# A change to a kernel

A Trainium2 kernel in raw Bass. Each change is traced through the code before it is run; then its result is given, and at the end why.

## The inputs

From the reference program:

~~~python
D_MODEL = 1024
BATCH = 1
SEQ = 256
DEPTH = 2
D_MIX = D_MODEL
HEAD_DIM = 64
A_HEADS = 6
A_DIM = A_HEADS * HEAD_DIM
IDX_HEADS = 4
IDX_DIM = 64
TOPK_MAX = 256
Q_BLOCK = 128
B_HEADS = 6
B_DK = 64
B_DV = 64
B_DIM = B_HEADS * B_DV
HGRN_CHUNK = 64
C_GROUPS = 4
C_DIM = D_MIX - A_DIM - B_DIM
C_GROUP_DIM = C_DIM // C_GROUPS
C_CHUNK = 128
ROPE_THETA = 10000.0
F_DENSE = 2816
N_EXPERTS = 8
TOP_K = 2
F_EXPERT = 3584
N_DENSE = (DEPTH + 1) // 2
N_MOE = DEPTH // 2
EPS = 1e-6
IN_WIDTHS = (A_DIM, HEAD_DIM, HEAD_DIM, IDX_HEADS * IDX_DIM, IDX_DIM, IDX_HEADS, B_HEADS * B_DK, B_HEADS * B_DK, B_HEADS * B_DV, B_HEADS * B_DV, 2 * C_DIM)
IN_DIM = sum(IN_WIDTHS)
N_HEADS = 16
HEAD_DIM_2 = D_MODEL // N_HEADS
HD = N_HEADS * HEAD_DIM_2
ROT_DIM = HEAD_DIM_2 // 4
ROPE_THETA_2 = 500000.0
N_KV_GROUPS = 2
HEADS_PER_GROUP = N_HEADS // N_KV_GROUPS
CMP_LEN = 32
CMP_STRIDE = 16
CMP_HIDDEN = 256
SLC_LEN = 64
SLC_TOPK = 16
WIN = 512
D_FF = 2816
CONV_W = 3
RMS_EPS = 1e-6
def setup_inputs(seed=0):
    out = dict(first_inputs(seed))
    for name, value in second_inputs(seed + 1).items():
        if name != "x":
            out[name + "_2"] = value
    return out
def setup_inputs(seed=0):
    import zlib
    import numpy as np
    out = dict(_drawn_inputs(seed))
    spreads = {}
    factors = {'hgrn_out_norm': 5.776,
     'gmlp_vnorm_g': 6.969,
     'gmlp_vnorm_b': 5.397,
     'gmlp_b_s': 8.0,
     'a_norm_2': 4.771,
     'a_b_f_2': 2.905,
     'a_q_gain_2': 8.0,
     'a_k_gain_2': 7.431,
     'kv_norm_2': 8.0,
     'kc_pe_2': 8.0,
     'vc_pe_2': 62.87,
     'kc_gain_2': 22.422,
     'ks_gain_2': 8.0,
     'kw_gain_2': 8.0,
     'b_norm_2': 8.0,
     'b_b_gate_2': 47.689,
     'b_q_gain_2': 8.0,
     'f_norm_2': 2.732,
     'f_conv_b_2': 5.722}
    for name, (base, spread) in spreads.items():
        noise = np.random.default_rng([zlib.crc32(name.encode()), seed]).standard_normal(out[name].shape)
        drawn = base * np.exp(spread * noise) if base else spread * noise
        out[name] = __import__('jax').numpy.asarray(drawn.astype(out[name].dtype))
    for name, factor in factors.items():
        out[name] = (out[name] * factor).astype(out[name].dtype)
    return out
~~~

## The kernel

This version passes the check below. Parts that the changes do not touch are left out, as marked.

~~~python
from contextlib import ExitStack, contextmanager
import numpy as np
import concourse.bass as bass
from concourse import mybir
F32 = mybir.dt.float32
F32R = mybir.dt.float32r
I32 = mybir.dt.int32
U32 = mybir.dt.uint32
ALU = mybir.AluOpType
ACT = mybir.ActivationFunctionType
AX = mybir.AxisListType
P = 128
D = 1024
KC = D // P
T = 256
TB = T // P
HD = 64
EPS = 1e-6
NEG = -1e30
GONE = -3e38
# ... lines 21 to 25 left out
IN_DIM = 2884
F_DENSE = 2816
N_EXPERTS, F_EXPERT = 8, 3584
HEADS2 = 16
FA_DIM = 3 * D + HEADS2
N_CMP = 15
KV_DIM = 768
NSA_DIM = D + 3 * HEADS2
MOE_SLOTS = 6 * N_EXPERTS * F_EXPERT // 512
FG = 512
NT = FG // P
# ... lines 37 to 42 left out
C_ID = 0
# ... lines 44 to 84 left out
        self.parts, self.nth, self.first, self.last, self._at = [], [], [], [], []
        n = 0
        for kind, nh, W, turn in parts:
# ... lines 88 to 112 left out
    def got(self, sem, k=1):
        self.waited[sem] = self.waited.get(sem, 0) + k
        return self._value(self.waited[sem], sem)
    def sent(self, sem, k=1):
        self.signalled[sem] = self.signalled.get(sem, 0) + k
        return self._value(self.signalled[sem], sem)
    @contextmanager
    def loop(self, n, rates):
        before = (dict(self.waited), dict(self.signalled))
# ... lines 122 to 130 left out
def build(nc, a, consts, out):
    with ExitStack() as ctx:
        def semaphore(name):
            return ctx.enter_context(nc.semaphore(name))
# ... lines 135 to 157 left out
        gain_free = semaphore("gain_free")
# ... lines 159 to 163 left out
        cmp_free = semaphore("cmp_free")
        w_used = semaphore("w_used")
# ... lines 166 to 171 left out
        x_ready = semaphore("x_ready")
# ... lines 173 to 177 left out
        heads_tr = semaphore("heads_tr")
# ... lines 179 to 207 left out
        conv_tr = semaphore("conv_tr")
        conv_sb = semaphore("conv_sb")
        raw_tr = semaphore("raw_tr")
# ... lines 211 to 217 stand in the diff
        bgate_added = semaphore("bgate_added")
        gates_sig = semaphore("gates_sig")
        lin_evac = semaphore("lin_evac")
        rows_ready = semaphore("rows_ready")
# ... lines 222 to 230 left out
        heads_ready = semaphore("heads_ready")
# ... lines 232 to 244 left out
        dup_ready = semaphore("dup_ready")
        blk_lo = semaphore("blk_lo")
        cmp_out = semaphore("cmp_out")
        kc_normed = semaphore("kc_normed")
        dve_step = semaphore("dve_step")
# ... lines 250 to 253 left out
        ld_cmp = semaphore("ld_cmp")
        ld_gain = semaphore("ld_gain")
# ... lines 256 to 260 left out
        def sb(name, shape, dt=F32):
# ... lines 262 to 266 left out
        xT_hi = sb("xT_hi", [P, KC, T], F32R)
        xT_lo = sb("xT_lo", [P, KC, T], F32R)
        aT_hi = sb("aT_hi", [P, NT, T], F32R)
        aT_lo = sb("aT_lo", [P, NT, T], F32R)
        X = sb("X", [P, TB, D])
        Zf = sb("Z", [P, TB * FA_DIM])
        mix = sb("mix", [P, TB, D])
# ... lines 274 to 277 left out
        ps = ctx.enter_context(nc.psum_tensor("ps", [P, 8, 512], F32))
        ident = const[:, C_ID:C_ID + P]
        ones = const[:, C_M01 + P:C_M01 + 2 * P]
        def zrows(width):
            return Zf[:, 0:TB * width].rearrange("p (b n) -> p b n", b=TB)
        acc = Zf[:, 0:2048].rearrange("p (b n) -> p b n", b=TB)
        H = Zf[:, 2048:4096].rearrange("p (b n) -> p b n", b=TB)
# ... lines 285 to 298 left out
        rstd = sm(2)
        stat_a = sm(32)
        stat_b = sm(32)
        rowmax, negmax, rowsum, rinv = (sm(16, i=4) for _ in range(4))
        cos1, sin1 = sm(64, b=2), sm(64, b=2)
        cos2, sin2 = sm(16, b=2), sm(16, b=2)
        cosc, sinc = sm(8), sm(8)
# ... lines 306 to 327 left out
        ar = Cut(arena)
        mod = ar(3 * D, m=3)
        a1 = ar.at
        attP = ar(1024)
# ... lines 332 to 337 left out
        attP_b = ar(1024)
        idx_rel = ar(1024)
# ... lines 340 to 342 left out
        ar.at = a1
        h_QK = ar(1536)
        h_W = ar(1536, i=2)
        ar.at = a1 + 6144
# ... lines 347 to 357 left out
        ar.at = a1 + 3072
# ... lines 359 to 362 left out
        ar.at = 0
        kvT = ar(4 * T, n=4)
        kv_v = ar(512, b=2)
        kcT = ar(32, g=2)
        vcr = ar(128, rows=N_CMP, g=2)
        b2 = ar.at
        attP2 = ar(1024)
        attT2 = ar(1024)
        qa, ka = ar(TB * HEADS2 * 66, b=2), ar(TB * HEADS2 * 66, b=2)
        attP2b, attT2b = ar(1024), ar(1024)
# ... lines 373 to 380 stand in the diff
        convT = ar(44 * 4)
        conv_rows = ar(512, j=4)
# ... lines 383 to 408 stand in the diff
        both = [("heads", 4, 66, None)] * 2
        four = [("full", 4, (b + 1) * P, "only") for b in range(TB)]
        fa = Attention(both + both + four + both + four + both + four + four, count)
# ... lines 412 to 414 left out
        def twice(x, shape):
            return x.unsqueeze(2).to_broadcast(shape)
# ... lines 417 to 425 left out
        ar.at = a1
# ... lines 427 to 443 left out
        ksg, kwg, kcg = lp[:, 144:208], lp[:, 208:272], lp[:, 272:336]
        bgate = lp[:, 336:384]
        nqg = lp[:, 384:448]
        plan = []
        def rows(w, c0, nk, f0, nf):
# ... lines 449 to 457 left out
        def linears():
# ... lines 459 to 467 left out
            for n in "kv":
                w = a[f"{n}c_w1_2"]
                s[f"{n}c"] = [(8, 256, rows(w, 0, 8, 0, 256)), (8, 256, rows(w, 8, 8, 0, 256))]
            s["nsa_in"] = linear_slots(a["b_w_in_2"][0], NSA_DIM)
            s["nsa_out"] = linear_slots(a["b_w_out_2"][0], D)
            return s
# ... lines 474 to 480 stand in the diff
        def first_slot(i):
            return max(0, 6 * i - 2)
        def gate_slot(g):
            return max(0, 3 * g - 1)
        LEN, BASE = [], {}
# ... lines 486 to 495 left out
        def _(sp):
# ... lines 497 to 499 left out
            def load(src, nk, nf):
                nonlocal n
                r = n % RAW
                if n >= RAW:
                    sp.wait_ge(w_used, n - RAW + 1)
                dst = raw[:, r, 0:nk * nf].rearrange("p (k f) -> p k f", k=nk)
                sp.dma_start(dst, src).then_inc(raw_full[r], 16)
                n += 1
# ... lines 508 to 556 left out
        def _(pool):
            counts = Counts(pool)
            got, sent = counts.got, counts.sent
            def load(dst, src, sem, **how):
                pool.dma_start(dst, src, **how).then_inc(sem, 16)
# ... lines 562 to 567 left out
            def gain_row(src):
                pool.wait_ge(gain_free, got(gain_free))
                load(gain, src.partition_broadcast(P), ld_gain)
# ... lines 571 to 606 left out
            gain_row(a["a_norm_2"][0])
            def conv_params(l):
                pool.wait_ge(conv_free, got(conv_free))
                load(conv_rows[0:44, 0:3, :], a["f_conv_w_2"][l].rearrange("j (t p) -> t j p", p=P), ld_conv)
                load(conv_rows[0:44, 3, :], a["f_conv_b_2"][l].rearrange("(t p) -> t p", p=P), ld_conv)
# ... lines 612 to 623 stand in the diff
            counts = Counts(act)
            got, sent = counts.got, counts.sent
            n, stop = [0], [ROUTED]
            def split():
# ... lines 628 to 630 left out
                if k >= HI:
                    act.wait_ge(w_used, k - HI + 1)
                act.activation(w_hi[:, k % HI, 0:LEN[k]], raw[:, r, 0:LEN[k]], ACT.Copy).then_inc(w_hi_ready, 1)
                n[0] += 1
            def upto(k):
                while n[0] <= min(k, stop[0] - 1):
                    split()
            def linear(name):
                upto(BASE[name] + len(SL[name]) - 1 + HI - 1)
            def experts(to, base):
                def silu(i, k):
                    act.wait_ge(w_used, k + 1)
# ... lines 643 to 645 left out
                def act_high():
                    act.wait_ge(to.act_tr, got(to.act_tr))
                    act.activation(aT_hi[:, :, 0:P], ps[:, 2, :].rearrange("p (j t) -> p j t", j=NT),
                                   ACT.Copy).then_inc(to.act_hi, 1)
                def gathered_high(e):
                    x0 = e % 2 * P
                    act.wait_ge(to.gathered, got(to.gathered))
                    for k in range(2):
                        act.activation(xT_hi[:, 4 * k:4 * k + 4, x0:x0 + P],
                                       ps[:, 6 + k, :].rearrange("p (c t) -> p c t", c=4),
                                       ACT.Copy).then_inc(to.xg_hi_ready, 1)
                def back_columns():
                    act.wait_ge(to.back_tr, got(to.back_tr))
                    act.activation(backT, ps[:, 3, 0:T], ACT.Copy).then_inc(to.back_sb, 1)
                def expert_rows(k):
                    act.wait_ge(w_used, k + 1)
                    act.activation(e_out.rearrange("p (k n) -> p k n", k=2), ps[:, 4:6, :],
                                   ACT.Copy).then_inc(to.out_sb, 1)
# ... lines 664 to 679 left out
                upto(base + first_slot(len(GROUPS) - 1) + 5 + HI - 1)
                act_high()
# ... lines 682 to 693 stand in the diff
                    act.activation(H[:, b, :], src[:, b, :], ACT.Square, accum_out=sumsq[:, b:b + 1]).then_inc(sumsq_ready, 1)
            def root(x, times=1):
                for _ in range(times):
                    act.wait_ge(root_in, got(root_in))
                    act.activation(x, x, ACT.Sqrt).then_inc(root_out, 1)
            def norm():
                act.wait_ge(x_ready, got(x_ready))
                square_sums(X)
                root(rstd)
                to_columns()
            def attend(at, bufs, Ts, places_of, heads=()):
                heads = iter(heads)
                def exps(i):
                    _, nh, W = at.parts[i]
# ... lines 708 to 714 left out
                def copies(i):
                    kind, nh, W = at.parts[i]
# ... lines 717 to 730 left out
                def out_high(i):
                    act.wait_ge(att_out, at.scored(i))
                    o = at.outs(i) - 1
                    hi, _ = places_of(i)
# ... lines 735 to 744 left out
            def copy_heads(dst, banks, rows_):
                act.wait_ge(heads_tr, got(heads_tr))
                for k, (bank, w) in enumerate(banks):
                    act.activation(dst[0:rows_, 512 * k:512 * k + w], ps[0:rows_, bank, 0:w], ACT.Copy).then_inc(heads_sb, 1)
# ... lines 749 to 843 left out
            act.wait_ge(x_ready, got(x_ready))
# ... lines 845 to 849 left out
            for s in (sinc, cosc):
                act.activation(s[0:N_CMP, :], s[0:N_CMP, :], ACT.Sin).then_inc(sines, 1)
# ... lines 852 to 854 left out
            act.activation(stat_b, stat_b, ACT.Exp, scale=-1.0).then_inc(lf_exp, 1)
            act.wait_ge(lf_exp, sent(lf_exp))
            act.wait_ge(lf_one, got(lf_one))
            act.activation(stat_b, stat_b, ACT.Ln).then_inc(lf_ln, 1)
# ... lines 859 to 862 left out
            def conv_layer(name):
                act.wait_ge(conv_tr, got(conv_tr))
                act.activation(convT, ps[:, 7, 0:176], ACT.Copy).then_inc(conv_sb, 1)
                norm()
                dense(name, True)
# ... lines 868 to 899 stand in the diff
        @block.tensor
        def _(pe):
# ... lines 902 to 908 left out
                return [w[:, k % of, 0:LEN[k]].rearrange("p (k f) -> p k f", k=nk)
                        for w, of in ((w_hi, HI), (w_lo, RAW))]
            def three(out_, lh, ll, rh, rl, start, stop):
# ... lines 912 to 918 stand in the diff
                while i < len(slots):
                    nk, nf, _ = slots[i]
                    per = KC // nk
                    if gi >= 2:
                        pe.wait_ge(lin_evac, got(lin_evac))
                    for part in range(per):
                        hi, lo = slot(nk)
                        for k in range(nk):
                            c = part * nk + k
                            for b in range(blocks):
                                if cond:
                                    xh, xl = (x[:, c // 2, c % 2 * P:c % 2 * P + P] for x in (xT_hi, xT_lo))
                                else:
                                    xh, xl = (x[:, c, b * P:(b + 1) * P] for x in (xT_hi, xT_lo))
# ... lines 933 to 947 stand in the diff
            def attend(at, bufs, Ts, ops):
                def transposed(i):
                    kind, nh, W = at.parts[i]
# ... lines 951 to 970 left out
                def scores(i):
                    q, k, _, heads = ops[i]
                    _, nh, W = at.parts[i]
# ... lines 974 to 982 left out
                def sums(i):
                    v = ops[i][2]
                    _, nh, W = at.parts[i]
# ... lines 986 to 1012 left out
            def dense():
                def hidden(g, m):
                    hi, lo = slot(KC)
# ... lines 1016 to 1119 left out
            for l in range(2):
# ... lines 1121 to 1132 left out
                for b in range(TB):
                    W = (b + 1) * P
# ... lines 1135 to 1161 left out
                def products(level):
                    W = h_W[:, level % 2, :]
# ... lines 1164 to 1251 left out
            pe.wait_ge(heads_ready, got(heads_ready))
# ... lines 1253 to 1264 left out
            def conv_layer(l):
                pe.wait_ge(ld_conv, 32 * (l + 1))
                for j in range(4):
                    last = pe.transpose(ps[:, 7, j * 44:(j + 1) * 44], conv_rows[0:44, j, :], ident[0:44, 0:44])
                last.then_inc(conv_tr, 1)
                pe.wait_ge(conv_sb, got(conv_sb))
                to_columns(H)
                dense()
# ... lines 1273 to 1325 stand in the diff
            def nsa_blocks(hb, copied):
                g = hb // 2
                qT = nqT[hb % 2]
# ... lines 1329 to 1342 left out
        def _(dve):
# ... lines 1344 to 1347 left out
            def split():
                k = n[0]
                dve.wait_ge(w_hi_ready, got(w_hi_ready))
                dve.tensor_tensor(w_lo[:, k % RAW, 0:LEN[k]], raw[:, k % RAW, 0:LEN[k]],
                                  w_hi[:, k % HI, 0:LEN[k]].bitcast(F32), ALU.subtract).then_inc(w_lo_ready, 1)
                n[0] += 1
            def upto(k):
                while n[0] <= min(k, stop[0] - 1):
                    split()
            def step(ins):
                ins.then_inc(dve_step, 1)
                dve.wait_ge(dve_step, sent(dve_step))
            def tt(o, x, y, op):
                step(dve.tensor_tensor(o, x, y, op))
            def ts(o, x, s1, op0, s2=None, op1=None):
                if op1 is None:
                    step(dve.tensor_scalar(o, x, s1, None, op0))
                else:
# ... lines 1366 to 1372 stand in the diff
                    nk, nf, _ = slots[i]
                    per = KC // nk
# ... lines 1375 to 1394 stand in the diff
                dve.wait_ge(sumsq_ready, got(sumsq_ready, 2))
                gains[0] += 16
                dve.wait_ge(ld_gain, gains[0])
                inv_root(rstd, sumsq, D)
                scale = gain
                if adaptive:
                    stt(mod[:, 1, :], mod[:, 1, :], 1.0, gain, ALU.add, ALU.mult)
                    scale = mod[:, 1, :]
                for b in range(TB):
                    stt(H[:, b, :], X[:, b, :], rstd[:, b:b + 1], scale, ALU.mult, ALU.mult)
                    if adaptive:
                        tt(H[:, b, :], H[:, b, :], mod[:, 0, :], ALU.add)
# ... lines 1407 to 1414 stand in the diff
                    dve.wait_ge(lin_evac, sent(lin_evac))
                return evac
            def into_residual(gate):
                def evac(gi, bank, f, nf):
# ... lines 1419 to 1424 left out
                    beat().then_inc(lin_evac, 1)
                    dve.wait_ge(lin_evac, sent(lin_evac))
                return evac
            mods = [0]
            def ada(name):
# ... lines 1430 to 1432 left out
                cb = condT.unsqueeze(2).to_broadcast([P, KC, P])
                dve.tensor_tensor(xT_lo[:, 0:4, :].rearrange("p a (b m) -> p (a b) m", b=2), cb, xT_hi[:, 0:4, :].rearrange("p a (b m) -> p (a b) m", b=2).bitcast(F32), ALU.subtract).then_inc(cond_cols, 1)
# ... lines 1435 to 1438 left out
                def evac(gi, bank, f, nf):
                    dve.tensor_tensor(flat[:, f:f + nf], flat[:, f:f + nf], ps[:, bank, 0:nf], ALU.add).then_inc(lin_evac, 1)
                    dve.wait_ge(lin_evac, sent(lin_evac))
                linear(name, evac)
            def beat():
                return dve.tensor_copy(tick[:, 1:2], tick[:, 0:1])
# ... lines 1445 to 1457 left out
            def rope(x, nh, half, cos, sin, tmp, rows_=P):
                x1, x2 = x[:, :, 0:half], x[:, :, half:2 * half]
                cb = cos.unsqueeze(1).to_broadcast([rows_, nh, half])
                sb_ = sin.unsqueeze(1).to_broadcast([rows_, nh, half])
                t = [m[:, 0:nh * half].rearrange("p (h d) -> p h d", h=nh) for m in tmp]
                for o, x_, y in ((t[0], x1, cb), (t[1], x2, sb_), (t[2], x2, cb), (t[3], x1, sb_)):
                    dve.tensor_tensor(o, x_, y, ALU.mult).then_inc(dve_step, 1)
                dve.wait_ge(dve_step, sent(dve_step, 4))
                tt(x1, t[0], t[1], ALU.subtract)
                tt(x2, t[2], t[3], ALU.add)
            def attend(at, bufs, places_of, ops):
                def maxima(i):
                    _, nh, W = at.parts[i]
# ... lines 1471 to 1475 left out
                    for h in range(nh):
                        dve.tensor_tensor_reduce(
                            out=bufs[s % 3][:, h * 256:h * 256 + W],
                            in0=ps[:, 4 * (1 - s % 2) + h % 2, (h // 2) * 256:(h // 2) * 256 + W], in1=mask,
                            scale=HD ** -0.5, scalar=GONE, op0=ALU.add, op1=ALU.max,
# ... lines 1481 to 1625 left out
            def head_norm(dst, src, nh, g, rows_=P, sq=None):
                x = src
                t = sq[0:rows_, 0:nh * HD].rearrange("p (h d) -> p h d", h=nh)
                tt(t, x, x, ALU.mult)
                step(dve.tensor_reduce(stat_a[0:rows_, 0:nh], t, AX.X, ALU.add))
                inv_root(stat_a[0:rows_, 0:nh], stat_a[0:rows_, 0:nh], HD)
                tt(dst, x, stat_a[0:rows_, 0:nh].unsqueeze(2).to_broadcast([rows_, nh, HD]), ALU.mult)
                tt(dst, dst, g[0:rows_, :].unsqueeze(1).to_broadcast([rows_, nh, HD]), ALU.mult)
# ... lines 1634 to 1647 left out
            for l in range(2):
                ada(f"ada{l}0")
                beat().then_inc(x_ready, 1)
# ... lines 1651 to 1657 stand in the diff
                             cos1[:, b, :], sin1[:, b, :], rope_t)
                for i, col in enumerate((AK, IK)):
                    step(dve.tensor_copy(k_twice[:, i], twice(z[:, :, col:col + HD], [P, TB, 2, HD])))
                dve.tensor_scalar(iw_half, z[:, :, IW:IW + IDX_HEADS], IDX_HEADS ** -0.5, None, ALU.mult).then_inc(heads_ready, 1)
                dve.wait_ge(heads_ready, sent(heads_ready))
                for b in range(TB):
                    W = (b + 1) * P
# ... lines 1665 to 1854 left out
                beat().then_inc(gain_free, 1)
                dve.wait_ge(gain_free, sent(gain_free))
            beat().then_inc(x_ready, 1)
            dve.wait_ge(x_ready, sent(x_ready))
            dve.wait_ge(sumsq_ready, got(sumsq_ready, 2))
            gains[0] += 16
            dve.wait_ge(ld_gain, gains[0])
# ... lines 1862 to 1864 left out
            beat().then_inc(gain_free, 1)
            dve.wait_ge(gain_free, sent(gain_free))
# ... lines 1867 to 1871 left out
            for b in range(TB):
                angles(posf[:, b:b + 1], inv2, 8, sin2[:, b, :], cos2[:, b, :])
            angles(posf[0:N_CMP, 2:3], inv2[0:N_CMP, :], 8, sinc[0:N_CMP, :], cosc[0:N_CMP, :])
            beat().then_inc(angles_ready, 1)
            dve.wait_ge(angles_ready, sent(angles_ready))
            beat().then_inc(x_ready, 1)
# ... lines 1878 to 1884 stand in the diff
            log_sigmoid(fa_logf, fa_logf, lf_t)
            beat().then_inc(fa_logf_ready, 1)
            dve.wait_ge(fa_logf_ready, sent(fa_logf_ready))
            for src0, dst, g in ((0, qa, qg), (D, ka, kg)):
# ... lines 1889 to 1903 left out
            beat().then_inc(heads_ready, 1)
            dve.wait_ge(heads_ready, sent(heads_ready))
# ... lines 1906 to 1911 left out
            beat().then_inc(gain_free, 1)
            dve.wait_ge(gain_free, sent(gain_free))
            linear("fa_out", into_residual(False))
            def conv_layer(name):
                beat().then_inc(x_ready, 1)
                dve.wait_ge(x_ready, sent(x_ready))
# ... lines 1918 to 1922 left out
                beat().then_inc(gain_free, 1)
                dve.wait_ge(gain_free, sent(gain_free))
            conv_layer("conv0")
            beat().then_inc(cmp_free, 1)
# ... lines 1927 to 1996 stand in the diff
            def gates_of(b, hb, kind):
                return z[:, b, D + kind * HEADS2 + 4 * hb:D + kind * HEADS2 + 4 * hb + 4]
# ... lines 1999 to 2010 left out
            beat().then_inc(gain_free, 1)
            dve.wait_ge(gain_free, sent(gain_free))
# ... lines 2013 to 2037 left out
~~~

## The check

Each version is built for the chip and then run in the instruction-level simulator with its race detector on. The run must end, and the outputs must be finite and agree with the reference within bounds. A version can fail by a data race, a semaphore race, a deadlock, NaN or inf, wrong values, a read of memory that it has not written, or a refusal by the build. The simulator fills memory that was never written with NaN and refuses most reads of bytes that still belong to an earlier tile.

## Change 1, to the kernel above

~~~diff
--- before.py
+++ after.py
@@ -211,7 +211,6 @@
         raw_sb = semaphore("raw_sb")
         blk_ready = semaphore("blk_ready")
         blk_hi = semaphore("blk_hi")
-        hid_done = semaphore("hid_done")
         hid_sb = semaphore("hid_sb")
         kc_tr = semaphore("kc_tr")
         kc_sb = semaphore("kc_sb")
@@ -373,8 +372,8 @@
         fa_sq = ar(1024)
         qTb, kTb = ([Zf[:, b * FA_DIM + 1024 * i:b * FA_DIM + 1024 * (i + 1)] for i in range(2)] for b in range(2))
         ar.at = b2 + 2048
-        nq_sq = ar(1024)
-        nrope = [ar(256) for _ in range(4)]
+        attP2d = ar(1024)
+        ar(1024)
         nqT = [ar(512), ar(512)]
         attP2c, attT2c = ar(1024), ar(1024)
         ar.at = b2
@@ -383,26 +382,32 @@
         cgate = ar(1024)
         cval = ar(1024)
         ar.at = b2
-        rawdup = ar(512, b=2)
-        rawT = ar(512)
-        pe_rows = ar(128, rows=16)
-        peT = ar(16)
-        blk32 = ar(480, l=16)
-        hidT = ar(60, c=2)
-        w2c = ar(256)
+        rawdup = [ar(512, b=2) for _ in range(2)]
+        rawT = [ar(512) for _ in range(2)]
+        pe_rows = [ar(128, rows=16) for _ in range(2)]
+        peT = [ar(16) for _ in range(2)]
+        blk32 = [ar(480, l=16) for _ in range(2)]
+        hidT = [ar(60, c=2) for _ in range(2)]
+        w2c = [ar(128) for _ in range(2)]
         kc_n = ar(128, rows=N_CMP, g=2)
         kc_t = ar(128, rows=N_CMP, g=2)
-        kv_sq = ar(512)
+        kv_sq = ar(512, i=2, b=2, h=2)
         crope = [ar(16, rows=N_CMP) for _ in range(4)]
-        krope = [ar(32) for _ in range(4)]
+        krope = [ar(32, b=2, h=2) for _ in range(4)]
         ks_twice = ar(1024, i=2, b=2, g=2, s=2)
         kc_twice = ar(256, rows=N_CMP, g=2, s=2)
+        nrope = [ar(256, b=2, h=HEADS2) for _ in range(4)]
+        zk = Zf[:, 0:TB * KV_DIM].rearrange("p (b n) -> p b n", b=TB)
+        zn = Zf[:, TB * KV_DIM:TB * (KV_DIM + NSA_DIM)].rearrange("p (b n) -> p b n", b=TB)
+        gain_n = Zf[:, 5120:6144]
+        blk_hl = [[x[:, 2 * i:2 * i + 2, :].rearrange("p a t -> p (a t)")[:, 0:480] for x in (aT_hi, aT_lo)]
+                  for i in range(2)]
         def pairs_of(bank):
             return ps[:, bank:bank + 2, :].rearrange("p k n -> p (k n)")[:, 0:768]
         def halves(x, level):
             v = x.rearrange("p (n two m) -> p n two m", two=2, m=1 << level)
             return v[:, :, 0, :], v[:, :, 1, :]
-        att_bufs, fa_bufs, nsa_bufs = (attP, idx_rel, attP_b), (attP2, fa_sq, attP2b), (attP2, nq_sq, attP2c)
+        att_bufs, fa_bufs, nsa_bufs = (attP, idx_rel, attP_b), (attP2, fa_sq, attP2b), (attP2, attP2d, attP2c)
         att_T, fa_T, nsa_T = (attT, attT_b), (attT2, attT2b), (attT2, attT2c)
         count = {"all": 0, "scored": 0, "outs": 0}
         dsa = [Attention([("full", nh, (b + 1) * P, "only") for b in range(TB) for nh in (4, 2)], count) for _ in range(2)]
@@ -474,7 +479,7 @@
         SL = linears()
         N_GROUPS = F_DENSE // DG
         ORDER = ["ada00", "in0", "out0", "ada01", "ffn0", "ada10", "in1", "out1", "ada11", "over", "moe",
-                 "fa_in", "fa_out", "conv0", "kv", "kc", "vc", "nsa_in", "nsa_out", "conv1"]
+                 "fa_in", "fa_out", "conv0", "kv", "nsa_in", "kc", "vc", "nsa_out", "conv1"]
         E_GROUPS = F_EXPERT // FG
         GROUPS = [(e, g) for e in range(N_EXPERTS) for g in range(E_GROUPS)]
         LAST = len(GROUPS) - 1
@@ -612,12 +617,12 @@
                 gain_row(a["f_norm_2"][l])
             conv_params(0)
             gain_row(a["kv_norm_2"])
-            for n in "kv":
-                pool.wait_ge(cmp_free, got(cmp_free))
-                load(pe_rows, a[f"{n}c_pe_2"].rearrange("(l s) d -> l (s d)", s=2), ld_cmp)
-                load(w2c[:, 0:128].rearrange("p (c n) -> p c n", c=2),
+            load(gain_n, a["b_norm_2"][0].partition_broadcast(P), ld_gain)
+            pool.wait_ge(cmp_free, got(cmp_free))
+            for i, n in enumerate("kv"):
+                load(pe_rows[i], a[f"{n}c_pe_2"].rearrange("(l s) d -> l (s d)", s=2), ld_cmp)
+                load(w2c[i].rearrange("p (c n) -> p c n", c=2),
                      a[f"{n}c_w2_2"].rearrange("(c p) n -> p c n", p=P), ld_cmp)
-            gain_row(a["b_norm_2"][0])
             conv_params(1)
         @block.scalar
         def _(act):
@@ -682,12 +687,12 @@
                 k = base + MOE_SLOTS - 1
                 upto(k + HI - 1)
                 expert_rows(k)
-            def to_columns(first=0):
+            def to_columns(first=0, bank=0):
                 for k in range(first // 2, 4):
                     c = max(first, 2 * k)
                     act.wait_ge(tr_psum, got(tr_psum))
                     act.activation(xT_hi[:, c:2 * k + 2, :],
-                                   ps[:, k, :].rearrange("p (k t) -> p k t", k=2)[:, c - 2 * k:2, :],
+                                   ps[:, bank + k, :].rearrange("p (k t) -> p k t", k=2)[:, c - 2 * k:2, :],
                                    ACT.Copy).then_inc(xT_hi_ready, 1)
             def square_sums(src):
                 for b in range(TB):
@@ -868,32 +873,31 @@
             conv_layer("conv0")
             norm()
             linear("kv")
-            root(stat_a[:, 0:2], 4)
-            copy_heads(kvT.rearrange("p n t -> p (n t)"), [(0, 512), (1, 512)], P)
-            for n_ in "kv":
+            to_columns(bank=4)
+            root(stat_a[:, 0:8])
+            for i in range(2):
                 act.wait_ge(raw_tr, got(raw_tr))
-                act.activation(rawT, ps[:, 2, :], ACT.Copy).then_inc(raw_sb, 1)
-                act.activation(peT, ps[:, 3, 0:16], ACT.Copy).then_inc(raw_sb, 1)
+                act.activation(rawT[i], ps[:, 4 + i, :], ACT.Copy).then_inc(raw_sb, 1)
+                act.activation(peT[i], ps[:, 7, 16 * i:16 * i + 16], ACT.Copy).then_inc(raw_sb, 1)
+            copy_heads(kvT.rearrange("p n t -> p (n t)"), [(4, 512), (5, 512)], P)
+            for i in range(2):
                 act.wait_ge(blk_ready, got(blk_ready))
-                act.activation(xT_hi[:, 0:2, :].rearrange("p a t -> p (a t)")[:, 0:480],
-                                         blk32.rearrange("p l n -> p (l n)"), ACT.Copy).then_inc(blk_hi, 1)
-                linear(f"{n_}c")
-                act.wait_ge(hid_done, got(hid_done))
-                for c in range(2):
-                    ins = act.activation(hidT[:, c, :], ps[:, 4 + c, 0:2 * N_CMP], ACT.Gelu_apprx_tanh)
-                ins.then_inc(hid_sb, 1)
-                if n_ == "k":
-                    root(stat_a[0:N_CMP, 0:2])
-                    act.wait_ge(kc_tr, got(kc_tr))
-                    act.activation(kcT[:, :, 0:N_CMP],
-                                             ps[:, 7, 0:32].rearrange("p (g n) -> p g n", g=2)[:, :, 0:N_CMP],
-                                             ACT.Copy).then_inc(kc_sb, 1)
-            norm()
+                act.activation(blk_hl[i][0], blk32[i].rearrange("p l n -> p (l n)"), ACT.Copy).then_inc(blk_hi, 1)
             linear("nsa_in")
             act.wait_ge(bgate_added, got(bgate_added))
-            z = zrows(NSA_DIM)
-            act.activation(z[:, :, D:NSA_DIM], z[:, :, D:NSA_DIM], ACT.Sigmoid).then_inc(gates_sig, 1)
-            root(stat_a[:, 0:16], 2)
+            act.activation(zn[:, :, D:NSA_DIM], zn[:, :, D:NSA_DIM], ACT.Sigmoid).then_inc(gates_sig, 1)
+            linear("kc")
+            root(stat_a)
+            for i in range(2):
+                act.wait_ge(w_used, BASE["kc"] + 2 * i + 2)
+                for c in range(2):
+                    ins = act.activation(hidT[i][:, c, :], ps[:, (6, 4)[i] + c, 0:2 * N_CMP], ACT.Gelu_apprx_tanh)
+                ins.then_inc(hid_sb, 1)
+            linear("vc")
+            root(stat_b[0:N_CMP, 0:2])
+            act.wait_ge(kc_tr, got(kc_tr))
+            act.activation(kcT[:, :, 0:N_CMP], ps[:, 1, 0:32].rearrange("p (g n) -> p g n", g=2)[:, :, 0:N_CMP],
+                           ACT.Copy).then_inc(kc_sb, 1)
             attend(nsa, nsa_bufs, nsa_T, nsa_places, [(nqT[0], None), (nqT[1], None), (nqT[0], 7), (nqT[1], 14)])
             linear("nsa_out")
             conv_layer("conv1")
@@ -912,7 +916,7 @@
                 pe.matmul(out_, lh, rh, start=start, stop=False)
                 pe.matmul(out_, lh, rl, start=False, stop=False)
                 return pe.matmul(out_, ll, rh, start=False, stop=stop)
-            def linear(name, blocks=TB, cond=False):
+            def linear(name, blocks=TB, cond=False, between={}):
                 f = gi = 0
                 slots = SL[name]
                 i = 0
@@ -933,15 +937,17 @@
                                 last = three(ps[:, 2 * (gi % 2) + b, 0:nf], xh, xl, hi[:, k, :], lo[:, k, :],
                                              c == 0, c == KC - 1)
                         last.then_inc(w_used, 1)
+                    if gi in between:
+                        between[gi]()
                     i += per
                     gi += 1
                 got(lin_evac, min(2, gi))
-            def to_columns(src, first=0):
+            def to_columns(src, first=0, bank=0):
                 pe.wait_ge(rows_ready, got(rows_ready))
                 for k in range(first // 2, 4):
                     for c in range(max(first, 2 * k), 2 * k + 2):
                         for b in range(TB):
-                            last = pe.transpose(ps[:, k, (c % 2) * T + b * P:(c % 2) * T + (b + 1) * P],
+                            last = pe.transpose(ps[:, bank + k, (c % 2) * T + b * P:(c % 2) * T + (b + 1) * P],
                                                 src[:, b, c * P:(c + 1) * P], ident)
                     last.then_inc(tr_psum, 1)
                 pe.wait_ge(xT_ready, got(xT_ready, 4 - first // 2))
@@ -1273,53 +1279,53 @@
             conv_layer(0)
             to_columns(H)
             linear("kv")
-            z = zrows(KV_DIM)
-            pe.wait_ge(heads_ready, got(heads_ready))
-            for i in range(4):
-                for b in range(TB):
-                    last = pe.transpose(ps[:, i // 2, (i % 2) * T + b * P:(i % 2) * T + (b + 1) * P],
-                                        ks_twice[:, i // 2, b, i % 2].rearrange("p s d -> p (s d)"), ident)
-            last.then_inc(heads_tr, 1)
+            to_columns(H, bank=4)
+            def raw_columns():
+                pe.wait_ge(dup_ready, got(dup_ready))
+                pe.wait_ge(ld_cmp, 64)
+                for i in range(2):
+                    for g in range(2):
+                        for b in range(TB):
+                            pe.transpose(ps[:, 4 + i, g * T + b * P:g * T + (b + 1) * P],
+                                         rawdup[i][:, b, g * P:(g + 1) * P], ident)
+                    pe.transpose(ps[:, 7, 16 * i:16 * i + 16], pe_rows[i], ident[0:16, 0:16]).then_inc(raw_tr, 1)
+            def key_columns():
+                pe.wait_ge(heads_ready, got(heads_ready))
+                pe.wait_ge(raw_sb, got(raw_sb, 4))
+                for i in range(4):
+                    for b in range(TB):
+                        last = pe.transpose(ps[:, 4 + i // 2, (i % 2) * T + b * P:(i % 2) * T + (b + 1) * P],
+                                            ks_twice[:, i // 2, b, i % 2].rearrange("p s d -> p (s d)"), ident)
+                last.then_inc(heads_tr, 1)
+            linear("nsa_in", between={0: raw_columns, 1: key_columns})
+            z = zn
             pe.wait_ge(heads_sb, got(heads_sb, 2))
-            for i, name in enumerate("kv"):
-                pe.wait_ge(dup_ready, got(dup_ready))
-                for g in range(2):
-                    for b in range(TB):
-                        pe.transpose(ps[:, 2, g * T + b * P:g * T + (b + 1) * P], rawdup[:, b, g * P:(g + 1) * P], ident)
-                pe.wait_ge(ld_cmp, 32 * (i + 1))
-                pe.transpose(ps[:, 3, 0:16], pe_rows, ident[0:16, 0:16]).then_inc(raw_tr, 1)
+            for i in range(2):
                 pe.wait_ge(blk_lo, got(blk_lo))
-                bh, bl = (x[:, 0:2, :].rearrange("p a t -> p (a t)")[:, 0:480].rearrange("p (l n) -> p l n", l=16)
-                          for x in (xT_hi, xT_lo))
+                bh, bl = (x.rearrange("p (l n) -> p l n", l=16) for x in blk_hl[i])
                 for part in range(2):
                     hi, lo = slot(8)
                     for c in range(2):
                         for k in range(8):
                             lpair = 8 * part + k
-                            last = three(ps[:, 4 + c, 0:2 * N_CMP], hi[:, k, c * P:(c + 1) * P],
+                            last = three(ps[:, (6, 4)[i] + c, 0:2 * N_CMP], hi[:, k, c * P:(c + 1) * P],
                                          lo[:, k, c * P:(c + 1) * P], bh[:, lpair, :], bl[:, lpair, :],
                                          lpair == 0, lpair == 15)
-                    if part == 0:
-                        last.then_inc(w_used, 1)
-                last.then_inc(hid_done, 1)
+                    last.then_inc(w_used, 1)
+            pe.wait_ge(lin_evac, got(lin_evac, 0))
+            for i in range(2):
                 pe.wait_ge(hid_sb, got(hid_sb))
                 for g in range(2):
                     for c in range(2):
-                        last = pe.matmul(ps[0:N_CMP, 6, g * HD:(g + 1) * HD], hidT[:, c, g * N_CMP:(g + 1) * N_CMP],
-                                         w2c[:, c * HD:(c + 1) * HD], start=c == 0, stop=c == 1)
-                        if g == c == 0:
-                            last.then_inc(w_used, 1)
+                        last = pe.matmul(ps[0:N_CMP, 2 * i, g * HD:(g + 1) * HD], hidT[i][:, c, g * N_CMP:(g + 1) * N_CMP],
+                                         w2c[i][:, c * HD:(c + 1) * HD], start=c == 0, stop=c == 1)
                 last.then_inc(cmp_out, 1)
-                if name == "k":
-                    pe.wait_ge(kc_normed, got(kc_normed))
-                    for g in range(2):
-                        last = pe.transpose(ps[:, 7, g * 16:g * 16 + N_CMP],
-                                            kc_twice[:, g].rearrange("p s d -> p (s d)"), ident[0:N_CMP, 0:N_CMP])
-                    last.then_inc(kc_tr, 1)
-                    pe.wait_ge(kc_sb, got(kc_sb))
-            to_columns(H)
-            linear("nsa_in")
-            z = zrows(NSA_DIM)
+            pe.wait_ge(kc_normed, got(kc_normed))
+            for g in range(2):
+                last = pe.transpose(ps[:, 1, g * 16:g * 16 + N_CMP],
+                                    kc_twice[:, g].rearrange("p s d -> p (s d)"), ident[0:N_CMP, 0:N_CMP])
+            last.then_inc(kc_tr, 1)
+            pe.wait_ge(kc_sb, got(kc_sb))
             pe.wait_ge(heads_ready, got(heads_ready))
             def nsa_rows(hb):
                 return [lambda h, b: z[:, b, (2 * hb + h) * P:(2 * hb + h + 1) * P]]
@@ -1366,7 +1372,7 @@
                     step(dve.tensor_scalar(o, x, s1, s2, op0, op1))
             def stt(o, x, s, y, op0, op1):
                 step(dve.scalar_tensor_tensor(o, x, s, y, op0, op1))
-            def linear(name, evac):
+            def linear(name, evac, between={}):
                 f = gi = i = 0
                 slots = SL[name]
                 while i < len(slots):
@@ -1375,20 +1381,24 @@
                     upto(BASE[name] + i + per - 1 + 2)
                     dve.wait_ge(w_used, BASE[name] + i + per)
                     evac(gi, 2 * (gi % 2), f, nf)
+                    if gi in between:
+                        between[gi]()
                     f += nf
                     i += per
                     gi += 1
-            def to_columns(first=0):
+            def to_columns(first=0, bank=0):
                 for k in range(first // 2, 4):
                     c = max(first, 2 * k)
                     dve.wait_ge(xT_hi_ready, got(xT_hi_ready))
                     dve.tensor_tensor(xT_lo[:, c:2 * k + 2, :],
-                                      ps[:, k, :].rearrange("p (k t) -> p k t", k=2)[:, c - 2 * k:2, :],
+                                      ps[:, bank + k, :].rearrange("p (k t) -> p k t", k=2)[:, c - 2 * k:2, :],
                                       xT_hi[:, c:2 * k + 2, :].bitcast(F32), ALU.subtract).then_inc(xT_ready, 1)
-            def inv_root(o, x, width):
+            def inv_root(o, x, width, overlapped=None):
                 ts(o, x, 1.0 / width, ALU.mult, EPS, ALU.add)
                 dve.reciprocal(o, o).then_inc(root_in, 1)
                 dve.wait_ge(root_in, sent(root_in))
+                if overlapped:
+                    overlapped()
                 dve.wait_ge(root_out, got(root_out))
             gains = [0]
             def norm(adaptive):
@@ -1407,8 +1417,7 @@
                 beat().then_inc(rows_ready, 1)
                 dve.wait_ge(rows_ready, sent(rows_ready))
                 to_columns()
-            def into_rows(width):
-                z = zrows(width)
+            def into_rows(z):
                 def evac(gi, bank, f, nf):
                     step(dve.tensor_copy(z[:, 0, f:f + nf], ps[:, bank, 0:nf]))
                     dve.tensor_copy(z[:, 1, f:f + nf], ps[:, bank + 1, 0:nf]).then_inc(lin_evac, 1)
@@ -1651,7 +1660,7 @@
                 dve.wait_ge(x_ready, sent(x_ready))
                 norm(True)
                 z = zrows(IN_DIM)
-                linear(f"in{l}", into_rows(IN_DIM))
+                linear(f"in{l}", into_rows(zrows(IN_DIM)))
                 for b in range(TB):
                     for c0, nh in ((AQ, 7), (IQ, 5)):
                         rope(z[:, b, c0:c0 + nh * HD].rearrange("p (h d) -> p h d", h=nh), nh, 32,
@@ -1878,7 +1887,7 @@
             dve.wait_ge(x_ready, sent(x_ready))
             dve.wait_ge(sines, got(sines, 4))
             norm(False)
-            linear("fa_in", into_rows(FA_DIM))
+            linear("fa_in", into_rows(zrows(FA_DIM)))
             z = zrows(FA_DIM)
             tt(fa_logf, z[:, :, 3 * D:FA_DIM], bf_b.unsqueeze(1).to_broadcast([P, TB, HEADS2]), ALU.add)
             lf_t = stat_b.rearrange("p (b h) -> p b h", b=2)
@@ -1927,70 +1936,90 @@
             dve.wait_ge(cmp_free, sent(cmp_free))
             beat().then_inc(x_ready, 1)
             dve.wait_ge(x_ready, sent(x_ready))
+            gains[0] += 16
             norm(False)
-            linear("kv", into_rows(KV_DIM))
-            z = zrows(KV_DIM)
-            for i, (c0, g) in enumerate(((256, ksg), (512, kwg))):
-                for b in range(TB):
-                    x = z[:, b, c0:c0 + P].rearrange("p (h d) -> p h d", h=2)
-                    head_norm(x, x, 2, g, sq=kv_sq)
-                    rope(x, 2, 8, cos2[:, b, :], sin2[:, b, :], krope)
-                    step(dve.tensor_copy(ks_twice[:, i, b], twice(x, [P, 2, 2, HD])))
+            for b in range(TB):
+                stt(H[:, b, :], X[:, b, :], rstd[:, b:b + 1], gain_n, ALU.mult, ALU.mult)
+            beat().then_inc(rows_ready, 1)
+            linear("kv", into_rows(zk))
+            to_columns(bank=4)
+            def blocked_rows(x, h):
+                return x.rearrange("p b (h d) -> p b h d", h=h)
+            def rope_of(x, cos, sin, tmp):
+                shape = [P, TB, x.shape[2], 8]
+                cb, sb_ = (y.unsqueeze(2).to_broadcast(shape) for y in (cos, sin))
+                x1, x2 = x[:, :, :, 0:8], x[:, :, :, 8:16]
+                for o, x_, y in ((tmp[0], x1, cb), (tmp[1], x2, sb_), (tmp[2], x2, cb), (tmp[3], x1, sb_)):
+                    dve.tensor_tensor(o, x_, y, ALU.mult).then_inc(dve_step, 1)
+                dve.wait_ge(dve_step, sent(dve_step, 4))
+                tt(x1, tmp[0], tmp[1], ALU.subtract)
+                tt(x2, tmp[2], tmp[3], ALU.add)
+            for i in range(2):
+                for side in range(2):
+                    step(dve.tensor_copy(
+                        rawdup[i].rearrange("p b (g s d) -> p b g s d", g=2, s=2)[:, :, :, side, :],
+                        blocked_rows(zk[:, :, i * P:(i + 1) * P], 2)))
+            beat().then_inc(dup_ready, 1)
+            keys = [blocked_rows(zk[:, :, c0:c0 + P], 2) for c0 in (256, 512)]
+            for i, x in enumerate(keys):
+                tt(kv_sq[:, i], x, x, ALU.mult)
+            step(dve.tensor_reduce(stat_a[:, 0:8], kv_sq.rearrange("p i b h d -> p (i b h) d"), AX.X, ALU.add))
+            def values():
+                for kind, c0 in enumerate((384, 640)):
+                    step(dve.tensor_copy(kv_v[:, :, kind * P:(kind + 1) * P], zk[:, :, c0:c0 + P]))
+            inv_root(stat_a[:, 0:8], stat_a[:, 0:8], HD, values)
+            for i, (x, g) in enumerate(zip(keys, (ksg, kwg))):
+                scale = stat_a[:, 4 * i:4 * i + 4].rearrange("p (b h) -> p b h", b=TB)
+                tt(x, x, scale.unsqueeze(3).to_broadcast([P, TB, 2, HD]), ALU.mult)
+                tt(x, x, g.unsqueeze(1).unsqueeze(1).to_broadcast([P, TB, 2, HD]), ALU.mult)
+                rope_of(x, cos2, sin2, krope)
+                for side in range(2):
+                    step(dve.tensor_copy(ks_twice[:, i, :, :, side, :], x))
             beat().then_inc(heads_ready, 1)
-            dve.wait_ge(heads_ready, sent(heads_ready))
-            for kind, c0 in enumerate((384, 640)):
-                step(dve.tensor_copy(kv_v[:, :, kind * P:(kind + 1) * P], z[:, :, c0:c0 + P]))
-            for i, name in enumerate("kv"):
-                for g in range(2):
-                    for s in range(2):
-                        step(dve.tensor_copy(rawdup[:, :, g * P + s * HD:g * P + (s + 1) * HD],
-                                           z[:, :, i * P + g * HD:i * P + (g + 1) * HD]))
-                beat().then_inc(dup_ready, 1)
-                dve.wait_ge(dup_ready, sent(dup_ready))
-                dve.wait_ge(raw_sb, got(raw_sb, 2))
-                for s in range(2):
-                    part = slice(s * HD, (s + 1) * HD)
-                    for g in range(2):
-                        src = rawT[part, g * T:(g + 1) * T].rearrange("p (n l s) -> p s l n", l=8, s=2)[:, s, :, :]
+            def blocks():
+                dve.wait_ge(raw_sb, got(raw_sb, 4))
+                for i in range(2):
+                    for side in range(2):
+                        part = slice(side * HD, (side + 1) * HD)
+                        src = rawT[i][part, :].rearrange("p (g n l s) -> p s l g n", g=2, l=8, s=2)[:, side]
                         for half in range(2):
-                            o = blk32[part, 8 * half:8 * half + 8, g * N_CMP:(g + 1) * N_CMP]
-                            tt(o, src[:, :, half:half + N_CMP],
-                               peT[part, 8 * half:8 * half + 8].unsqueeze(2).to_broadcast([HD, 8, N_CMP]), ALU.add)
-                beat().then_inc(blk_ready, 1)
-                dve.wait_ge(blk_ready, sent(blk_ready))
-                dve.wait_ge(blk_hi, got(blk_hi))
-                bh, bl = (x[:, 0:2, :].rearrange("p a t -> p (a t)")[:, 0:480] for x in (xT_hi, xT_lo))
-                dve.tensor_tensor(bl, blk32.rearrange("p l n -> p (l n)"), bh.bitcast(F32), ALU.subtract).then_inc(blk_lo, 1)
-                dve.wait_ge(blk_lo, sent(blk_lo))
-                upto(BASE[f"{name}c"] + 1 + 2)
-                dve.wait_ge(w_used, BASE[f"{name}c"] + 2)
+                            o = blk32[i][part, 8 * half:8 * half + 8, :].rearrange("p l (g n) -> p l g n", g=2)
+                            w = peT[i][part, 8 * half:8 * half + 8].unsqueeze(2).unsqueeze(2)
+                            tt(o, src[:, :, :, half:half + N_CMP], w.to_broadcast([HD, 8, 2, N_CMP]), ALU.add)
+                    beat().then_inc(blk_ready, 1)
+                for i in range(2):
+                    dve.wait_ge(blk_hi, got(blk_hi))
+                    dve.tensor_tensor(blk_hl[i][1], blk32[i].rearrange("p l n -> p (l n)"),
+                                      blk_hl[i][0].bitcast(F32), ALU.subtract).then_inc(blk_lo, 1)
+            linear("nsa_in", into_rows(zn), between={0: blocks})
+            z = zn
+            dve.tensor_tensor(z[:, :, D:NSA_DIM], z[:, :, D:NSA_DIM], bgate.unsqueeze(1).to_broadcast([P, TB, 3 * HEADS2]), ALU.add).then_inc(bgate_added, 1)
+            q = blocked_rows(z[:, :, 0:D], HEADS2)
+            tt(mix[:, :, :], z[:, :, 0:D], z[:, :, 0:D], ALU.mult)
+            step(dve.tensor_reduce(stat_a, mix[:, :, :].rearrange("p b (h d) -> p (b h) d", d=HD), AX.X, ALU.add))
+            upto(BASE["vc"] + 1)
+            inv_root(stat_a, stat_a, HD)
+            for b in range(TB):
+                scale = stat_a[:, HEADS2 * b:HEADS2 * b + HEADS2]
+                tt(q[:, b], q[:, b], scale.unsqueeze(2).to_broadcast([P, HEADS2, HD]), ALU.mult)
+                tt(q[:, b], q[:, b], nqg.unsqueeze(1).to_broadcast([P, HEADS2, HD]), ALU.mult)
+            rope_of(q, cos2, sin2, nrope)
+            upto(BASE["vc"] + 1 + 2)
+            dve.wait_ge(cmp_out, got(cmp_out))
+            o6 = [ps[0:N_CMP, 2 * i, 0:P].rearrange("p (g d) -> p g d", g=2) for i in range(2)]
+            step(dve.tensor_copy(kc_n, o6[0]))
+            tt(kc_t, kc_n, kc_n, ALU.mult)
+            stat_c = stat_b[0:N_CMP, 0:2]
+            step(dve.tensor_reduce(stat_c, kc_t, AX.X, ALU.add))
+            def values_compressed():
                 dve.wait_ge(cmp_out, got(cmp_out))
-                o6 = ps[0:N_CMP, 6, 0:P].rearrange("p (g d) -> p g d", g=2)
-                if name == "k":
-                    step(dve.tensor_copy(kc_n, o6))
-                    head_norm(kc_n, kc_n, 2, kcg, N_CMP, kc_t.rearrange("p g d -> p (g d)"))
-                    rope(kc_n, 2, 8, cosc[0:N_CMP, :], sinc[0:N_CMP, :], crope, N_CMP)
-                    step(dve.tensor_copy(kc_twice, twice(kc_n, [N_CMP, 2, 2, HD])))
-                    beat().then_inc(kc_normed, 1)
-                    dve.wait_ge(kc_normed, sent(kc_normed))
-                    dve.wait_ge(kc_sb, got(kc_sb))
-                    beat().then_inc(cmp_free, 1)
-                    dve.wait_ge(cmp_free, sent(cmp_free))
-                else:
-                    step(dve.tensor_copy(vcr, o6))
-            beat().then_inc(gain_free, 1)
-            dve.wait_ge(gain_free, sent(gain_free))
-            beat().then_inc(x_ready, 1)
-            dve.wait_ge(x_ready, sent(x_ready))
-            norm(False)
-            linear("nsa_in", into_rows(NSA_DIM))
-            z = zrows(NSA_DIM)
-            dve.tensor_tensor(z[:, :, D:NSA_DIM], z[:, :, D:NSA_DIM], bgate.unsqueeze(1).to_broadcast([P, TB, 3 * HEADS2]), ALU.add).then_inc(bgate_added, 1)
-            dve.wait_ge(bgate_added, sent(bgate_added))
-            for b in range(TB):
-                x = z[:, b, 0:D].rearrange("p (h d) -> p h d", h=HEADS2)
-                head_norm(x, x, HEADS2, nqg, sq=nq_sq)
-                rope(x, HEADS2, 8, cos2[:, b, :], sin2[:, b, :], nrope)
+                step(dve.tensor_copy(vcr, o6[1]))
+            inv_root(stat_c, stat_c, HD, values_compressed)
+            tt(kc_n, kc_n, stat_c.unsqueeze(2).to_broadcast([N_CMP, 2, HD]), ALU.mult)
+            tt(kc_n, kc_n, kcg[0:N_CMP, :].unsqueeze(1).to_broadcast([N_CMP, 2, HD]), ALU.mult)
+            rope(kc_n, 2, 8, cosc[0:N_CMP, :], sinc[0:N_CMP, :], crope, N_CMP)
+            step(dve.tensor_copy(kc_twice, twice(kc_n, [N_CMP, 2, 2, HD])))
+            beat().then_inc(kc_normed, 1)
             beat().then_inc(heads_ready, 1)
             dve.wait_ge(heads_ready, sent(heads_ready))
             dve.wait_ge(gates_sig, got(gates_sig))
~~~

### Trace

1. Diff, in order.
- `hid_done` is deleted.
- Arena: `attP2d` takes the place of `nq_sq`. The compression buffers are doubled and `nrope` moves to the end. `zk`, `zn`, `gain_n` are views of Zf, and `blk_hl` are views of aT_hi/aT_lo.
- `ORDER` puts `nsa_in` before `kc`, `vc`.
- Pool: `gain_n` is loaded next to the kv gain, one `cmp_free` wait covers four `ld_cmp` loads, and one `gain_row` goes.
- ACT: `to_columns` gets `bank`, and the kv/nsa part is reordered.
- PE: `linear` gets `between`. Raw and key transposes sit inside `nsa_in` on banks 4, 5, 7. The hidden products use 6, 7 and 4, 5, the outputs banks 0 and 2, and `kc_tr` bank 1.
- DVE: the same reorder, with `blocks` after group 0 of `nsa_in`, `overlapped` in `inv_root`, and several beats without their own wait.

2. Arena. `b2` = 1024+512+32+128 = 1696. Offsets from b2: rawdup 0, rawT 1024, pe_rows 2048, peT 2304, blk32 2336, hidT 3296, w2c 3416, kc_n 3672, kc_t 3800, kv_sq 3928, crope 4440, krope 4504, ks_twice 4632, kc_twice 5656, nrope 5912 to 6936. The end is word 8632. The fa layout already reaches 1696+2048+4224+2048+1024 = 11040. No growth is shown.

3. Zf. zk is 0:1536, zn 1536:3680, H 2048:4096. Does the second H survive until it is transposed? kv evacuation writes only below 1536, and zn is written after PE `to_columns(H, bank=4)`, whose transposes finish before `xT_ready`. Closed. `gain_n` at 5120:6144 is loaded behind only `gain_free` of conv0. Whether conv0's dense part touches those columns depends on omitted lines.

4. Counts. `gains[0] += 16` plus the one in `norm` makes the wait cover both gain loads. `gain_free` loses one beat and one wait. `cmp_free` has one beat and one wait, and four loads give 64, matching `pe.wait_ge(ld_cmp, 64)`. `raw_sb` gets four increments and is waited by 4. The second `rows_ready` and first new `heads_ready` beats do not call `sent`, so later DVE self-waits are one low. They wait for less, so they cannot hang.

5. PSUM. PE's `linear` ends with `got(lin_evac, min(2, gi))` and no wait. Is kv evacuated before `nsa_in` writes banks 0 to 3? DVE runs `to_columns(bank=4)` after `linear("kv", ...)`, and PE waits for `xT_ready`. Closed. `pe.wait_ge(raw_sb, got(raw_sb, 4))` precedes the reuse of 4 and 5.

6. Weight slots. ACT's split k waits `w_used >= k - HI + 1`, and its `linear(name)` stops at `BASE[name] + len - 1 + HI - 1`. Let N = `BASE["nsa_in"]`, so kv's last slot is N-1. After `linear("kv")` ACT has split up to N-1+HI-1 = N+HI-2, and nothing further until `linear("nsa_in")`.

7. What stands before ACT's `linear("nsa_in")`: `to_columns(bank=4)`, one root, two `raw_tr` waits, `copy_heads` (waits `heads_tr`), and two `blk_ready` waits. In the removed code none of the waits between two weight linears needed a group of the following linear; here they do.

8. DVE in `nsa_in`, gi=0: `upto(BASE[name] + i + per - 1 + 2)` is N+per+1, and each split waits `w_hi_ready`. Only then come the evacuation and `between[0]()`, that is `blocks`, the sole source of `blk_ready`. With per=1 DVE needs high slot N+2; with per=2 it needs N+3. ACT has N+HI-2. So HI must be at least 4 for per=1, or 5 for per=2.

9. PE's need. `key_columns` follows gi=1, hence `heads_tr` needs 2·per slots: N..N+1 for per=1, N..N+3 for per=2. The second again asks HI >= 5, since ACT stands in `copy_heads` until then.

10. The value of HI is on an omitted line; can it be bounded? DVE's two slots of lookahead in kv require HI >= 3. A raw load of slot k waits `w_used >= k - RAW + 1`. ACT's end of a linear needs raw slot last+HI-1, so `w_used >= last + HI - RAW`. PE can reach last+1 before needing ACT again, so HI <= RAW+1. HI=5 therefore means RAW >= 4.

11. Space bound per partition. A slot holds `(8, 256)`, 2048 words, 8192 B. raw and w_lo have RAW slots each (index `k % RAW`), w_hi has HI. HI=5, RAW=4 is 13 slots, 106,496 B, if raw and w_lo do not share bytes. Visible others: xT 16,384; aT 8,192; X 8,192; Zf 24,704; mix 8,192; arena at least 44,160. Sum 109,824. Together that would be 216,320 B, above the about 208 KiB (212,992 B) the Trainium skill's SBUF page gives after the descriptor scratch. So, if they do not share bytes, HI=5 does not fit the passing kernel. That would leave HI=3 or HI=4.

12. per. `linear_slots` is omitted. `per = KC // nk` in both engines' `linear` and the `part` loop in PE's serve only slots with nk < 8, and 2048 words with nf=512 gives nk=4, per=2. `nsa_in` of 1072 columns is then 512, 512, 48, with slots 2, 2, 1.

13. Run with HI=3, per=2. ACT has split to N+1. PE runs gi=0 on N, N+1, then `raw_columns`. ACT copies raw and peT and stops at `heads_tr`. PE gi=1 wants slot N+2, whose high half ACT splits only in `linear("nsa_in")`. DVE stops in `upto(N+3)` on `w_hi_ready`. All three wait. With HI=4, per=2, slot N+2 exists but N+3 does not: the same ring. With HI=3, per=1, PE passes key_columns and ACT goes on to `blk_ready`, while DVE sits in `upto(N+2)` before `blocks`. Of HI=3 and HI=4, only HI=4 with per=1 escapes.

14. Step 7 compared with the later part: `upto(BASE["vc"] + 1)` on DVE asks for kc+3, and ACT's `linear("kc")` reaches kc+HI. That closes for HI=3. The later gelu wait for both vc slots closes the same way. The shortened lookahead there has no counterpart for `nsa_in`.

15. Remaining: the adjacent beats for `kc_normed` and `heads_ready` write one tick cell on one engine, a lesser doubt reached later. Zf under `gain_n` is unresolved. The first fault met is the ring between ACT (`heads_tr` or `blk_ready`), PE (slot N+2 or N+3) and DVE (`w_hi_ready`). It does not depend on timing, only on the omitted HI and slot shapes. The forecast is a hang in the first groups of `nsa_in`.

Verdict before the run: it deadlocks (chance of passing: 17 in 100).

### Result

The version failed with a data race.

~~~text
PsumBankConflict: PSUM bank conflict (core 0): Activation READ(ps) and the earlier PE WRITE(ps) both use PSUM bank 7, partitions 0-31, and nothing orders them: the earlier instruction is PE instruction #9901 and engine Activation is only synchronized with PE instructions through #9896.
Prior Instruction I-21923 :  PE Matmult out=[dt.float32@ps_set+3600:[[4096, 128], [1, 16]]] in=[dt.float32@const_set:[[3176, 16], [1, 16]], dt.float32@arena_set+3872:[[11520, 16], [1, 128]]] start_tensor_calc=True stop_tensor_calc=True is_transpose=True tile_size=(32, 128) tile_position=(0, 0)  update:S[raw_tr]++1
Current Instruction I-5658 : ACT Activation out=[dt.float32@arena_set+4000:[[11520, 128], [1, 16]]] in=[dt.float32@ps_set+3584:[[4096, 128], [1, 16]], 0, 1, 0] func=ActivationFunctionType.Copy  update:S[raw_sb]++1
~~~

## Trying a fix

The message sets ACT's read of `ps` at 3584, partitions 0-31 of bank 7, against PE's earlier write at 3600. Word 3584 is 7 * 512, so the read is the copy into `peT[0]`; 3600 is 16 further, the `pe_rows[1]` transpose, PE #9901. ACT's first `raw_tr` wait covers PE only through #9896, the `pe_rows[0]` transpose. After it PE issues four raw transposes into bank 5 and then #9901, with no wait for ACT. The change doubled `peT` but gave both passes disjoint columns of one bank. The hazard goes by bank and quadrant, as the Trainium skill's PSUM page says. The repair must separate the banks or order the accesses. Bank 6 is idle there, so `6 + i` keeps the overlap. Raw banks 4 and 5, hidden pairs 6, 7 and 4, 5, and outputs 0 and 2 already differ per pass.

~~~diff
--- before.py
+++ after.py
@@ -879,5 +879,5 @@
                 act.wait_ge(raw_tr, got(raw_tr))
                 act.activation(rawT[i], ps[:, 4 + i, :], ACT.Copy).then_inc(raw_sb, 1)
-                act.activation(peT[i], ps[:, 7, 16 * i:16 * i + 16], ACT.Copy).then_inc(raw_sb, 1)
+                act.activation(peT[i], ps[:, 6 + i, 0:16], ACT.Copy).then_inc(raw_sb, 1)
             copy_heads(kvT.rearrange("p n t -> p (n t)"), [(4, 512), (5, 512)], P)
             for i in range(2):
@@ -1289,5 +1289,5 @@
                             pe.transpose(ps[:, 4 + i, g * T + b * P:g * T + (b + 1) * P],
                                          rawdup[i][:, b, g * P:(g + 1) * P], ident)
-                    pe.transpose(ps[:, 7, 16 * i:16 * i + 16], pe_rows[i], ident[0:16, 0:16]).then_inc(raw_tr, 1)
+                    pe.transpose(ps[:, 6 + i, 0:16], pe_rows[i], ident[0:16, 0:16]).then_inc(raw_tr, 1)
             def key_columns():
                 pe.wait_ge(heads_ready, got(heads_ready))
~~~

PE's second pass now writes banks 5 and 7 while ACT reads 4 and 6. Bank 6 was last read in `to_columns(bank=4)`, closed by `xT_ready`; the hidden products reach it behind four `raw_sb` increments. No count or space changes. The weight ring of trace steps 8 to 13 comes just after this point and may have been hidden: ACT waits for `heads_tr` before `linear("nsa_in")`, with HI likely too small. That makes a deadlock the likelier end. Chance of passing: 24 in 100.

The patched version deadlocked.

~~~text
DeadlockException: Deadlock detected!
simulate(): machine quiescent with 47 timeline(s) still parked — deadlock:
  core 0 I-1773: parked on SemWait { wait: SyncWait { sync_type: semaphore, id: 146, ant_name: Some("w_used"), wait_mode: sem_ge_imm, wait_value: Some(842), wait_reg: None }, receive_overhead_ns: 0 }
  core 0 I-1914: parked on SemWait { wait: SyncWait { sync_type: semaphore, id: 144, ant_name: Some("conv_free"), wait_mode: sem_ge_imm, wait_value: Some(2), wait_reg: None }, receive_overhead_ns: 8 }
  core 0 I-21950: parked on DeviceAcquire { device: Engine { engine: PE, component: WAIT_STAGE }, role: OTHER, parts: DeviceParts { mask: 65535, mode: 0 } }
  core 0 I-21950: parked on SemWait { wait: SyncWait { sync_type: semaphore, id: 137, ant_name: Some("w_lo_ready"), wait_mode: sem_ge_imm, wait_value: Some(842), wait_reg: None }, receive_overhead_ns: 29 }
[cut]
~~~

### A second try, on top of the first

The first fault is gone: the bank conflict no longer shows, and the ring of trace steps 8 to 13 that it hid does. PE I-21950 waits for `w_lo_ready` 842, the low half of slot 841; I-1773, likely SP's raw load, waits for `w_used` 842; the message is cut. I-21950 follows the old raw transpose I-21923 by 27, room for one four-row slot, so 841 is likely N+3 and HI likely 4. DVE's `upto` before `blocks` wants that high half; ACT stops at `heads_tr` before `linear("nsa_in")`. The reorder left two groups unsupplied. ACT must split through N+3 before `copy_heads`; after `raw_tr`, N and N+1 are used, so buffers are free. The `kc_normed` wait is restored too, for the unordered `tick` writes doubted in step 15.

~~~diff
--- before.py
+++ after.py
@@ -880,4 +880,5 @@
                 act.activation(rawT[i], ps[:, 4 + i, :], ACT.Copy).then_inc(raw_sb, 1)
                 act.activation(peT[i], ps[:, 6 + i, 0:16], ACT.Copy).then_inc(raw_sb, 1)
+            upto(BASE["nsa_in"] + 3)
             copy_heads(kvT.rearrange("p n t -> p (n t)"), [(4, 512), (5, 512)], P)
             for i in range(2):
@@ -2021,4 +2022,5 @@
             step(dve.tensor_copy(kc_twice, twice(kc_n, [N_CMP, 2, 2, HD])))
             beat().then_inc(kc_normed, 1)
+            dve.wait_ge(kc_normed, sent(kc_normed))
             beat().then_inc(heads_ready, 1)
             dve.wait_ge(heads_ready, sent(heads_ready))
~~~

With N+3 split, DVE passes its lookahead into `blocks`, PE finishes group 1 and sends `heads_tr`, and ACT reaches `blk_ready` and then `linear("nsa_in")`. Of `w_used` the early splits need only counts that `raw_tr` already implies, and they advance the same counter, so no total changes. The restored wait counts DVE's own beat and cannot hang. Later `kc` and `vc` slots close on paper. Code after `blocks` has not yet run, so a further race there is the main risk. Chance of passing: 66 in 100.

The patched version passed the check.

The run confirms, in the simulator and not on a chip, that the bank split and the early `upto` together end the conflict and the ring; both are cures, and the change's order stays. HI 4 and slot N+3 are inferred, because the lines that set them are left out. On that inference slots N to N+2 were already split, so the second try's "two groups unsupplied" is too wide: of those groups only N+3 was missing. The restored `kc_normed` wait was never tested alone: no run reported its doubt.

## Why change 1 failed

The deciding rule, from the check and the Trainium skill's PSUM page, is that TensorE and ScalarE must be kept apart per bank and quadrant, not per address. In the old code the second write of bank 3 came behind `dup_ready`, which DVE raised only after its `raw_sb` wait.

The second fault's rule: an engine that supplies weight slots may wait for a result only after supplying every slot that this result needs. Before the change, ACT's waits between two linears needed no slot of the next one beyond those that its own lookahead had already split.

On a chip an actual overlap raises `PSUM_COLLISION` and can return wrong data, so the first fault is a timing-dependent harm.

The trace in hindsight. Step 5 went wrong by omission. It closed banks 0 to 3 and the reuse of 4 and 5, but never tested bank 7, which step 1 had listed. Step 13 then passed over the place with "ACT copies raw and peT". Even on the trace's own account this meeting precedes its ring, so step 15's "The first fault met is the ring" is false.

The ring of steps 8 to 13 is real but later: the run with only the bank edits deadlocked, and the patched version, in which ACT supplies slots through N+3 before `copy_heads`, passed.

Step 4 listed two beats without `sent` and missed `dup_ready`, `blk_ready` and `kc_normed`, the last of which step 15 names. It also tested them only for hanging.

To carry over. When a loop on PE signals another engine per trip and a change removes the handshake between trips, list the PSUM bank and quadrants of every trip's write against the other engine's reads of earlier trips. Disjoint columns of one bank in the same quadrant do not separate them. When a change moves a wait in front of a supplier's next batch, check that what the wait needs has already been supplied.
